# A change to a kernel

A Trainium2 kernel in Tile. Each change is traced through the code before it is run; then its result is given, and at the end why.

## The inputs

From the reference program:

~~~python
D_MODEL = 1024
BATCH = 1
SEQ = 2048
DEPTH = 1
EXPAND = 2
D_MIX = EXPAND * D_MODEL
D_CONV = D_MIX // 2
D_LRU = D_MIX - D_CONV
N_CONV_HEADS = 8
N_LRU_HEADS = 16
LRU_HEAD_DIM = D_LRU // N_LRU_HEADS
SHORT_CONV_WIDTH = 3
LRU_CONV_WIDTH = 4
RG_LRU_C = 8.0
RMS_EPS = 1e-6
IN_COLS = 4 * D_CONV + 2 * D_LRU
kernel_name = "hymba_shortconv_rglru_hybrid"
_drawn_inputs = setup_inputs
def setup_inputs(seed: int = 0) -> dict:
    key = jax.random.key(seed)
    ks = jax.random.split(key, 16)
    f32 = jnp.float32
    x = jax.random.normal(ks[0], (BATCH, SEQ, D_MODEL), f32)
    ln_g = 1.0 + 0.02 * jax.random.normal(ks[1], (D_MODEL,), f32)
    w_in = jax.random.normal(ks[2], (D_MODEL, IN_COLS), f32) * D_MODEL ** -0.5
    conv_w = jax.random.normal(ks[3], (SHORT_CONV_WIDTH, D_CONV), f32) * SHORT_CONV_WIDTH ** -0.5
    lru_conv_w = jax.random.normal(ks[4], (LRU_CONV_WIDTH, D_LRU), f32) * LRU_CONV_WIDTH ** -0.5
    lru_conv_b = 0.02 * jax.random.normal(ks[5], (D_LRU,), f32)
    w_a = jax.random.normal(ks[6], (N_LRU_HEADS, LRU_HEAD_DIM, LRU_HEAD_DIM), f32) * LRU_HEAD_DIM ** -0.5
    b_a = 0.02 * jax.random.normal(ks[7], (D_LRU,), f32)
    w_i = jax.random.normal(ks[8], (N_LRU_HEADS, LRU_HEAD_DIM, LRU_HEAD_DIM), f32) * LRU_HEAD_DIM ** -0.5
    b_i = 0.02 * jax.random.normal(ks[9], (D_LRU,), f32)
    a_init = jax.random.uniform(ks[10], (D_LRU,), f32, minval=0.9, maxval=0.999)
    lam = jnp.log(a_init) - jnp.log1p(-a_init)
    conv_out_g = 1.0 + 0.02 * jax.random.normal(ks[11], (D_CONV,), f32)
    lru_out_g = 1.0 + 0.02 * jax.random.normal(ks[12], (D_LRU,), f32)
    w_out = jax.random.normal(ks[13], (D_MIX, D_MODEL), f32) * D_MIX ** -0.5
    final_g = 1.0 + 0.02 * jax.random.normal(ks[14], (D_MODEL,), f32)
    return {"x": x, "ln_g": ln_g, "w_in": w_in, "conv_w": conv_w,
            "lru_conv_w": lru_conv_w, "lru_conv_b": lru_conv_b,
            "w_a": w_a, "b_a": b_a, "w_i": w_i, "b_i": b_i, "lam": lam,
            "conv_out_g": conv_out_g, "lru_out_g": lru_out_g,
            "w_out": w_out, "final_g": final_g}
def setup_inputs(seed=0):
    import zlib
    import numpy as np
    out = dict(_drawn_inputs(seed))
    spreads = {}
    factors = {'ln_g': 2.87,
     'b_a': 8.0,
     'b_i': 8.0,
     'conv_out_g': 32.34,
     'lru_out_g': 32.691,
     'final_g': 8.26,
     'lru_conv_b': 3.058}
    for name, (base, spread) in spreads.items():
        noise = np.random.default_rng([zlib.crc32(name.encode()), seed]).standard_normal(out[name].shape)
        drawn = base * np.exp(spread * noise) if base else spread * noise
        out[name] = __import__('jax').numpy.asarray(drawn.astype(out[name].dtype))
    for name, factor in factors.items():
        out[name] = (out[name] * factor).astype(out[name].dtype)
    return out
~~~

## The kernel

This version passes the check below. Parts that the changes do not touch are left out, as marked.

~~~python
from contextlib import ExitStack
import numpy as np
import concourse.bass as bass
import concourse.bacc as bacc
import concourse.tile as tile
from concourse import mybir
from concourse.bass_utils import run_bass_kernel_spmd
from concourse.masks import make_identity
from concourse._compat import with_exitstack
F32 = mybir.dt.float32
F32R = mybir.dt.float32r
AF = mybir.ActivationFunctionType
ALU = mybir.AluOpType
P = 128
D = 1024
S = 2048
C = 512
NC = S // C
NB = C // P
KT = D // P
EPS = 1e-6
PE = mybir.EngineType.PE
R = 32
NR = 3 * R
LN_G, CW, LW, LB, BA, BI, CG, LG = 0, 8, 32, 64, 72, 80, 88, 96
NPAR = 104
GB, GC, GX, GG, GLX, GLG = 0, 8, 16, 24, 32, 40
@with_exitstack
def hymba_kernel(ctx: ExitStack, tc: tile.TileContext, x, xt, w_in, par, lamc, w_gate, w_out, final_g, out):
    nc = tc.nc
    tp_ = ctx.enter_context(tc.tile_pool(name="tset", bufs=1))
    sp = ctx.enter_context(tc.tile_pool(name="sset", bufs=7))
    rawp = ctx.enter_context(tc.tile_pool(name="rawp", bufs=8))
    work = ctx.enter_context(tc.tile_pool(name="work", bufs=1))
    const = ctx.enter_context(tc.tile_pool(name="const", bufs=1))
    small = ctx.enter_context(tc.tile_pool(name="small", bufs=1))
    psu = ctx.enter_context(tc.tile_pool(name="psu", bufs=5, space=bass.MemoryType.PSUM))
    pss = ctx.enter_context(tc.tile_pool(name="pss", bufs=2, space=bass.MemoryType.PSUM))
    psn = ctx.enter_context(tc.tile_pool(name="psn", bufs=1, space=bass.MemoryType.PSUM))
    dram = ctx.enter_context(tc.tile_pool(name="dram", bufs=1, space=bass.MemoryType.DRAM))
    yd = [dram.tile([NB, P, 2 * KT, P], F32, name=f"yd{c}") for c in range(NC)]
    rsd = [dram.tile([2, NB, 3 * KT, P], F32, name=f"rsd{h}") for h in range(2)]
    rsx = [dram.tile([NB, P], F32, name=f"rsx{c}") for c in range(2)]
    xnd = [dram.tile([KT, P, C], F32, name=f"xnd{c}") for c in range(2)]
    sd = [dram.tile([7, P, 2, C], F32, name=f"sd{n}") for n in range(3 * KT)]
    so = {(ph, m): dram.tile([7, P, 2, C], F32, name=f"so{ph}{m}") for ph in range(2) for m in range(NB)}
    td = {(t, j): dram.tile([4, P, C], F32, name=f"td{t}{j}") for t in (2, 3) for j in range(NB)}
    od = [dram.tile([P, D], F32, name=f"od{b}") for b in range(S // P)]
    def wt(tag, name, n=2 * C, dt=F32, bufs=1):
        return work.tile([P, n], dt, tag=tag, bufs=bufs, name=name)
    IG, O2, HL = 2, 2, 4
    def piece(name):
        return rawp.tile([P, C], F32, tag="raw", name=name)
    def aux(name):
        return small.tile([P, C], F32, tag="aux", bufs=4, name=name)
    lam = const.tile([P, KT], F32, name="lam")
# ... lines 57 to 62 left out
    pt = const.tile([P, NPAR], F32, name="pt")
    nc.scalar.dma_start(pt, par)
    ident = const.tile([P, P], F32, name="ident")
    make_identity(nc, ident)
    eps = const.tile([P, 1], F32, name="eps")
    nc.vector.memset(eps, EPS)
    warm = const.tile([P, 1], F32, name="warm")
    nc.scalar.activation(out=warm, in_=eps, func=AF.Exp)
    sel = [const.tile([P, NR], F32R, name=f"sel{n}") for n in range(2)]
# ... lines 72 to 79 left out
    inv_hd = const.tile([NR, 1], F32, name="inv_hd")
    nc.vector.memset(inv_hd[:2 * R], 1.0 / 64)
    nc.vector.memset(inv_hd[2 * R:], 1.0 / 128)
    hx = const.tile([P, KT, 4], F32, name="hx")
    hp = const.tile([P, KT, 2], F32, name="hp")
    hl = const.tile([P, KT], F32, name="hl")
    klam = const.tile([P, KT], F32, name="klam")
    nklam = const.tile([P, KT], F32, name="nklam")
    def make_klam():
        w = [small.tile([P, KT], F32, tag=f"kl{j}", name="kl") for j in range(4)]
        neg, s, s2, acc = w
        nc.vector.tensor_scalar(out=neg, in0=lam, scalar1=-1.0, scalar2=None, op0=ALU.mult)
        nc.vector.tensor_tensor(out=s, in0=lam, in1=neg, op=ALU.min)
        nc.scalar.activation(out=s, in_=s, func=AF.Exp)
        nc.scalar.activation(out=warm, in_=eps, func=AF.Sqrt)
        return lambda: klam_rest(neg, s, s2, acc)
# ... lines 96 to 114 left out
    work_on = [None]
    def at(slots, *fs):
        if slots == 0:
            for f in fs:
                f()
        else:
            due.append([slots, fs])
    def tick():
        for item in due:
            item[0] -= 1
        now = [item for item in due if item[0] <= 0]
        due[:] = [item for item in due if item[0] > 0]
        for item in now:
            for f in item[1]:
                f()
        if work_on[0] is not None and next(work_on[0], 0) == 0:
            work_on[0] = None
    def tt(out, a, b, op, eng=None):
        (eng or nc.vector).tensor_tensor(out=out, in0=a, in1=b, op=op)
    def low(v, hl, eng=None):
        tt(hl[1], v, hl[0].bitcast(F32), ALU.subtract, eng)
    def s_tile(dst, i):
        t = sp.tile([P, 2, C], F32R, tag="s", name="s")
        dst[i] = (t[:, 0, :], t[:, 1, :])
        return t
    def s_plan(n, r, dst):
        a11, a12, a21, a22 = r
        t, tiles = {}, {}
        def add(i):
            if i == 2:
                t[2] = aux("s1")
                tt(t[2], a21, a22, ALU.add)
            elif i == 1:
                t[1] = aux("s2")
                tt(t[1], t[2], a11, ALU.subtract)
            elif i == 3:
                tt(a21, a11, a21, ALU.subtract)
            else:
                tt(t[1], a12, t[1], ALU.subtract)
        def val(i):
            return {0: a11, 1: t.get(1), 2: t.get(2), 3: a21, 4: a12, 5: t.get(1), 6: a22}[i]
        def hi(i):
            tiles[i] = s_tile(dst, i)
            nc.scalar.copy(dst[i][0], val(i))
        def lo(i, eng=None):
            low(val(i), dst[i], eng)
            if PLAIN <= n < 3 * KT:
                at(3 if eng else 2, lambda: nc.sync.dma_start(sd[n][i], tiles[i].bitcast(F32)))
        g = nc.gpsimd if PLAIN < n < 3 * KT else None
        return [lambda: (add(2), add(1)),
                lambda: (hi(0), lo(0, g), add(3)),
# ... lines 166 to 171 left out
    PLAIN = 3
    ORDER = (0, 1, 3, 2, 4, 5, 6)
    AFTER = (0, 4, 5, 1, 3, 2, 6)
    BLOCKS = (1, 3, 0, 2)
    def s_loads(src, dst, order=ORDER, at_=ORDER):
        def one(i, q):
            tile_ = s_tile(dst, i)
            nc.sync.dma_start(tile_.bitcast(F32), src[q])
        return [lambda: None] + [lambda i=i, q=q: one(i, q) for i, q in zip(order, at_)]
    home = {i: i for i in range(7)}
    def t_tile(i, j):
        hi = tp_.tile([P, C], F32R, tag=f"th{home[i]}{j}", name="th")
        lo = tp_.tile([P, C], F32R, tag=f"tl{home[i]}{j}", name="tl")
        return hi, lo
    class TPrep:
        def __init__(self, j, r, dst):
            self.j, self.r, self.dst, self.t = j, r, dst, {}
        def val(self, i):
            b11, b12, b21, b22 = (self.r.get(n) for n in range(4))
            return {0: b11, 1: self.t.get(1), 2: self.t.get(2), 3: b12, 4: b21, 5: b22,
                    6: self.t.get(1)}[i]
        def hi(self, i, v=None):
            self.dst[i, self.j] = hl = t_tile(i, self.j)
            nc.scalar.copy(hl[0], self.val(i) if v is None else v)
        def lo(self, i, eng=None, v=None):
            low(self.val(i) if v is None else v, self.dst[i, self.j], eng)
    steps = [(kind, 0, k) for k in range(KT) for kind in "lab"]
    steps += [(kind, 1, k) for kind, k in zip("lablab", (0, 1, 1, 1, 0, 0))]
# ... lines 200 to 202 left out
    X_LATE = (0, 1)
    cols = {"l": (GLX, GLG), "a": (GC, GX), "b": (GB, GG)}
    def set_of(n):
        kind, h, _ = steps[n]
        return h + (2 if kind == "o" else 0)
    def opens(n):
        return n > 0 and set_of(n) != set_of(n - 1)
    def load_z(h, m, zr, wait):
        r = [piece("raw") for _ in range(4)]
        fs = []
        for i in range(2):
            c, b = divmod(2 * m + i, NB)
# ... lines 215 to 218 left out
            def norms(dst, k0, n):
                dst = dst.rearrange("p (k t) -> p k t", k=n)
                if h == 1:
                    nc.sync.dma_start(dst, rs_[b:b + 1, k0:k0 + n, :].broadcast_to((P, n, P)))
                else:
                    for w in range(2):
                        nc.sync.dma_start(dst[w * 64:w * 64 + 64], rs_[b:b + 1, k0 + w * KT:k0 + w * KT + n, :]
                                          .broadcast_to((64, n, P)))
            for q in range(2):
# ... lines 228 to 235 left out
                zq = zq.rearrange("p (k t) -> p k t", k=NB)
                fs.append(lambda zz=zz, zq=zq: tt(zz, zz, zq, ALU.mult))
        if wait is not None:
            for i in range(2):
                at(max(wait + i, 1), *fs[2 * i:2 * i + 2])
        return r, fs
    def load_s(n, d=2):
        kind, h, k = steps[n]
        if kind == "o":
            return load_z(h, k, True, d)[0]
        r = [piece("raw") for _ in range(4)]
        r[1], r[2] = r[2], r[1]
        for i in range(2):
            for q in range(2):
                nc.sync.dma_start(r[2 * i + q], w_in[cols[kind][i] + k, q])
        return r
    hlc = [0]
    def hl_tile(name, n=1):
        hlc[0] += n
        return [wt("hl", name, dt=F32R, bufs=HL) for _ in range(n)]
    def hl_done(n):
        hlc[0] -= n
    place = [0]
    made = set()
    def may():
        p = place[0]
        if 8 <= p <= 12:
            return False
        return hlc[0] < (2 if p >= 20 or p <= 2 else 4)
    def w_blocks(t, j):
        k = j + (3 - t) * KT
        return [w_out[(k + i * NB) * P:(k + i * NB + 1) * P, q * C:(q + 1) * C]
                for i in range(2) for q in range(2)]
    def jobs():
        tjobs = [(t, j) for t in (2, 3) for j in range(NB)]
        for ph, m in ((0, 0), (0, 1), (1, 2), (1, 3)):
            (a11, a12, a21, a22), fs = load_z(ph, m, False, None)
            yield from (None,) * 4
            for f in fs[:2]:
                f()
            yield
            for f in fs[2:]:
                f()
            yield
            if m % 2:
                x_ = aux("s3")
                tt(x_, a11, a21, ALU.subtract)
                tt(a21, a21, a22, ALU.add)
            b = {}
            def blocks():
                if tjobs:
                    b[0] = tjobs.pop(0)
                    b[1] = [piece("traw") for _ in range(4)]
                    for p, src in zip(b[1], w_blocks(*b[0])):
                        nc.sync.dma_start(p, src)
            def sums():
                if b:
                    b11, b12, b21, b22 = b[1]
                    tt(b11, b12, b11, ALU.subtract)
                    tt(b12, b22, b12, ALU.subtract)
            def more():
                if b:
                    b11, b12, b21, b22 = b[1]
                    tt(b22, b22, b11, ALU.subtract)
                    tt(b21, b21, b22, ALU.subtract)
                    to = td[b[0]]
                    at(1, lambda: [nc.sync.dma_start(to[n], v) for n, v in enumerate((b22, b11, b12, b21))])
                    b.clear()
# ... lines 304 to 312 left out
            for n, (i, v, after) in enumerate(items):
# ... lines 314 to 318 left out
                t, = hl_tile("so")
                nc.scalar.copy(t[:, 0:C], v)
                def prev(t=t, i=i, v=v, after=after, dst=so[ph, m]):
                    tt(t[:, C:2 * C], v, t[:, 0:C].bitcast(F32), ALU.subtract)
                    after()
                    at(2, lambda: nc.sync.dma_start(
                        dst[i], t.bitcast(F32).rearrange("p (h c) -> p h c", h=2)))
                    at(3, lambda: hl_done(1))
# ... lines 327 to 340 left out
    class Change:
        def __init__(self, t, dst):
            self.t, self.dst, self.r = t, dst, {}
            old = dict(home)
            for i, was in ((5, 0), (4, 1), (0, 3), (7, 2), (3, 4), (1, 5), (2, 6), (6, 2)):
                home[i] = old[was]
            self.order = [(i, j) for i in (5, 4, 0, 7) for j in range(NB)]
            self.loaded = self.split = 0
        def slot(self, q):
            (self.of_x if self.t == 1 else self.of_w)(q)
        def cut(self, todo):
            for i, j in todo:
                if (i, j) not in self.dst:
                    self.dst[i, j] = t_tile(i, j)
                nc.scalar.copy(self.dst[i, j][0], self.r[i, j])
            for i, j in todo:
                low(self.r[i, j], self.dst[i, j])
        def get(self, i, j, dst):
            b = (0, None, None, None, 2, 3, None, 1)[i]
            self.r[i, j] = dst
            nc.sync.dma_start(dst, xnd[b % 2][j + b // 2 * NB])
        def pair(self, j):
            t2 = wt("hl", "traw", bufs=HL)
            self.get(0, j, t2[:, 0:C])
            self.get(7, j, t2[:, C:2 * C])
        def sums(self, j):
            b11, b12, b21, b22 = (self.r[i, j] for i in (0, 7, 4, 5))
            tt(b11, b12, b11, ALU.subtract)
            tt(b12, b22, b12, ALU.subtract)
            tt(b22, b22, b11, ALU.subtract)
            tt(b21, b21, b22, ALU.subtract)
            for i, v in ((2, b11), (3, b12), (1, b22), (6, b21)):
                self.r[i, j] = v
        def of_x(self, q):
            if q == -4:
                for j in range(NB):
                    self.get(5, j, piece("traw"))
            if q == 0:
                self.pair(0)
                self.pair(1)
            if q == 3:
                for j in range(NB):
                    self.get(4, j, piece("traw"))
                self.pair(2)
                self.pair(3)
            if 9 <= q <= 12:
                self.sums(q - 9)
            self.cut({1: ((5, 0), (5, 1)), 2: ((5, 2), (5, 3)), 4: ((0, 0), (0, 1)), 5: ((4, 0), (4, 1)),
                      6: ((4, 2), (4, 3)), 7: ((0, 2), (0, 3)), 8: ((7, 0), (7, 1)), 9: ((7, 2), (7, 3)),
                      11: ((1, 0),), 12: ((1, 1),), 13: ((1, 2), (1, 3)), 14: ((3, 0), (3, 1)),
                      15: ((3, 2), (3, 3)), 16: ((2, 0), (2, 1)), 17: ((2, 2), (2, 3)),
                      18: ((6, 0),), 19: ((6, 1),), 20: ((6, 2),), 21: ((6, 3),)}.get(q, ()))
        def of_w(self, q):
            if q == -3:
# ... lines 395 to 399 left out
                self.load(min(16, self.split + 6))
            if q in (6, 7, 9, 15):
                self.place((3, 1, 2, 6)[(6, 7, 9, 15).index(q)])
            self.cut({11: ((3, 0), (3, 1)), 12: ((3, 2), (3, 3)), 13: ((1, 0), (1, 1)), 14: ((1, 2), (1, 3)),
                      15: ((2, 0), (2, 1)), 16: ((2, 2), (2, 3)), 18: ((6, 0), (6, 1)),
                      19: ((6, 2), (6, 3))}.get(q, ()))
        def place(self, i):
            for j in range(NB):
                th, tl = self.dst[i, j] = t_tile(i, j)
                self.r[i, j] = tl.bitcast(F32)
                nc.sync.dma_start(self.r[i, j], td[self.t, j][(1, 2, 3, 6).index(i)])
        def load(self, n):
            for i, j in self.order[self.loaded:n]:
                b = {0: 0, 7: 1, 4: 2, 5: 3}[i]
                self.r[i, j] = piece("traw")
                nc.sync.dma_start(self.r[i, j], w_blocks(self.t, j)[b])
            self.loaded = max(n, self.loaded)
    rs0 = [small.tile([P, NB], F32, tag="rs4", bufs=2, name="rs0") for _ in range(2)]
    ss0 = [small.tile([P, NB], F32, tag="ss4", bufs=2, name="ss0") for _ in range(2)]
    def square(b):
        ss = ss0[b // NB][:, b % NB:b % NB + 1]
        if b in (1, 3):
            nc.vector.scalar_tensor_tensor(out=x0[b], in0=x0[b], scalar=1.0, in1=x0[b],
                                           op0=ALU.mult, op1=ALU.mult, accum_out=ss)
        else:
            out = x0[b] if b < NB else sp.tile([P, D], F32, tag="s", name="junk")
            nc.scalar.activation(out=out, in_=x0[b], func=AF.Square, accum_out=ss)
    def root(c, bs=slice(0, NB)):
        nc.scalar.activation(out=rs0[c][:, bs], in_=ss0[c][:, bs], func=AF.Sqrt, scale=1.0 / D, bias=eps)
        nc.vector.reciprocal(out=rs0[c][:, bs], in_=rs0[c][:, bs])
    rsb = {}
    def spread(c):
        rsb[c] = pss.tile([P, C], F32, tag="s", name="rsb")
        for b in range(NB):
            nc.tensor.transpose(rsb[c][:, b * P:(b + 1) * P],
                                rs0[c][:, b:b + 1].broadcast_to((P, P)), ident)
    def scaled_t(c, kt, dst):
        nc.vector.scalar_tensor_tensor(out=dst, in0=dst, scalar=pt[:, LN_G + kt:LN_G + kt + 1], in1=rsb[c],
                                       op0=ALU.mult, op1=ALU.mult)
    spun = [None]
    def spin(n):
        if spun[0] is None:
            spun[0] = psn.tile([P, 2 * KT * R], F32, tag="sums", name="spin")
        for _ in range(n):
            nc.tensor.transpose(spun[0][:, 0:P], ident, ident)
    def turn(kt, dst):
        tp = psu.tile([P, C], F32, tag="u", name="tp")
        for b in range(NB):
            nc.tensor.transpose(tp[:, b * P:(b + 1) * P], x0[NB + b][:, kt * P:(kt + 1) * P], ident)
        nc.scalar.activation(out=dst, in_=tp, func=AF.Copy, scale=pt[:, LN_G + kt:LN_G + kt + 1])
    def second_half():
        rs = [small.tile([P, NB], F32, tag="rs4", bufs=2, name="rs4") for _ in range(2)]
        def rows(c, b, ss):
            t = wt("hl", "xrow", bufs=HL)
            r0 = ((2 + c) * NB + b) * P
            nc.sync.dma_start(t, x[r0:r0 + P, :])
            at(3, lambda: nc.scalar.activation(out=t, in_=t, func=AF.Square, accum_out=ss[:, b:b + 1]))
        def root(c, ss):
            nc.scalar.activation(out=rs[c], in_=ss, func=AF.Sqrt, scale=1.0 / D, bias=eps)
            at(1, lambda: nc.vector.reciprocal(out=rs[c], in_=rs[c]))
            at(3, lambda: nc.sync.dma_start(rsx[c].rearrange("b p -> p b"), rs[c]))
        def cols(c, kt):
            t2 = wt("hl", "xcol", bufs=HL)
            rb, t = t2[:, 0:C], t2[:, C:2 * C]
            nc.sync.dma_start(rb.rearrange("p (b q) -> p b q", b=NB),
                              rsx[c].rearrange("(o b) p -> o b p", o=1).broadcast_to((P, NB, P)))
            nc.sync.dma_start(t, xt[kt * P:(kt + 1) * P, (2 + c) * C:(3 + c) * C])
            at(3, lambda: nc.vector.scalar_tensor_tensor(
                out=t, in0=t, scalar=pt[:, LN_G + kt:LN_G + kt + 1], in1=rb,
                op0=ALU.mult, op1=ALU.mult))
            at(5, lambda: nc.sync.dma_start(xnd[c][kt], t))
        free = [21 * k + s + 2 for k in range(KT) for s in (2, 15, 17, 20) if 21 * k + s > 20]
        ss = [small.tile([P, NB], F32, tag="ss4", bufs=2, name="ss4") for _ in range(2)]
        for c in range(2):
            for b in range(NB):
                at(free.pop(0) - 7, lambda c=c, b=b: rows(c, b, ss[c]))
            at(free[0] - 6, lambda c=c: root(c, ss[c]))
        for c in range(2):
            for kt in range(KT):
                at(free.pop(1) - 7, lambda c=c, kt=kt: cols(c, kt))
    normed = [False, False]
    sums, summed = [None], [0]
    def head_norms(h):
        sm_ = sums[0]
        rt, = hl_tile("rt")
        rh, rl = rt[:, 0:C], rt[:, C:2 * C]
        d = 2 if h else 0
        at(6 + d, lambda: hl_done(1))
        v = {}
        def split():
            nc.scalar.copy(rh, sm_)
            tt(rl, sm_, rh.bitcast(F32), ALU.subtract)
        def add():
            v["ps"] = pss.tile([P, C], F32, tag="s", name="norm_ps")[:NR, 0:KT * R]
            parts = [(n, q) for n in range(2) for q in (rh, rl)]
            for m, (n, q) in enumerate(parts):
                nc.tensor.matmul(v["ps"], sel[n], q[:, (1 - n) * KT * R:(2 - n) * KT * R],
                                 start=m == 0, stop=m == 3)
        def root():
            v["rs"] = aux("hn")[:NR, 0:KT * R]
            nc.vector.transpose(v["rs"], v["ps"])
            nc.scalar.activation(out=v["rs"], in_=v["rs"], func=AF.Sqrt, scale=inv_hd, bias=eps[:NR])
        def store():
            for w in range(3):
                k0 = (w + 1) % 3 * KT
                for q in range(4):
                    p0 = w * R + q * 8
                    nc.sync.dma_start(
                        rsd[h].rearrange("i b k t -> (i b) k t")[:, k0:k0 + KT, q * R:(q + 1) * R],
                        v["rs"][p0:p0 + 8].rearrange("p (k r) -> p k r", k=KT))
            normed[h] = True
        split()
        at(3 + d, add)
        at(4 + d, root)
        at(5 + d, lambda: nc.vector.reciprocal(out=v["rs"], in_=v["rs"]))
        at(5 + d, store)
    def head_sums(h, kt, y):
        if summed[0] == 0:
            sums[0] = psn.tile([P, 2 * KT * R], F32, tag="sums", name="sums")
        nc.vector.tensor_reduce(out=sums[0][:, kt * R:(kt + 1) * R].rearrange("p (q b) -> p q b", q=4),
                                in_=y.rearrange("p (b q a) -> p q b a", q=4, a=R),
                                axis=mybir.AxisListType.X, op=ALU.add, apply_transpose=True)
        summed[0] += 1
        if summed[0] == 2 * KT:
            summed[0] = 0
            at(0 if h else 7, lambda: head_norms(h))
    def finish(d0, h, kt, y, sil, gain):
        def f1():
            nc.vector.scalar_tensor_tensor(out=sil, in0=y, scalar=gain, in1=sil,
                                           op0=ALU.mult, op1=ALU.mult)
        def store():
            for i in range(2):
                nc.sync.dma_start(yd[2 * h + i][:, :, kt, :].rearrange("b p t -> p b t"),
                                  sil[:, i * C:(i + 1) * C].rearrange("p (b t) -> p b t", b=NB))
        at(d0, f1)
        at(d0 + (1 if kt == KT and h == 0 else 2), store)
        at(d0 + 2, lambda: nc.scalar.activation(out=y, in_=y, func=AF.Square))
        at(d0 + 3, lambda: head_sums(h, kt, y))
    def silu(g, late=0):
        sg = [None]
        def f1():
            sg[0] = wt("ig", "sg", bufs=IG)
            nc.scalar.activation(out=sg[0], in_=g, func=AF.Sigmoid)
        at(2 + late, f1)
        at(4 + late, lambda: tt(g, g, sg[0], ALU.mult, nc.gpsimd))
    def load_gate_w(k):
        bd = aux("bd")[:, 0:2 * P].rearrange("p (h m) -> p h m", h=2)
        bh = small.tile([P, 2, P], F32R, tag="bh", name="bh")
        bl = small.tile([P, 2, P], F32R, tag="bl", name="bl")
        nc.sync.dma_start(bd, w_gate[k])
        def part():
            nc.gpsimd.tensor_scalar(out=bh, in0=bd, scalar1=1.0, scalar2=0.0, op0=ALU.mult, op1=ALU.add)
            nc.gpsimd.tensor_tensor(out=bl, in0=bd, in1=bh.bitcast(F32), op=ALU.subtract)
        at(3, part)
        return bh, bl
    LO, HI = slice(0, 64), slice(64, P)
    N2 = 2 * C
    def lru(h, k, late=0, early=0):
# ... lines 558 to 561 left out
        else:
            nc.scalar.copy(o1[:, 0:4], hx[:, k, :])
        v = {}
        lw = [pt[:, LW + 8 * j + k:LW + 8 * j + k + 1] for j in range(4)]
        def c0():
            v["u"] = wt("u", "u")
            nc.scalar.activation(out=v["u"], in_=o1[:, 1:1 + N2], func=AF.Identity, scale=lw[0],
                                 bias=pt[:, LB + k:LB + k + 1])
        def cj(j):
            nc.vector.scalar_tensor_tensor(out=v["u"], in0=o1[:, 1 + j:1 + j + N2], scalar=lw[j],
                                           in1=v["u"], op0=ALU.mult, op1=ALU.add)
        def keep():
            if h == 0:
                nc.scalar.copy(hx[:, k, :], o1[:, N2:N2 + 4])
        def sth():
            v["st"] = st = hl_tile("st", 2)
            at(6, lambda: hl_done(2))
            for j, hi in enumerate((LO, HI)):
                nc.scalar.copy(st[j][hi], v["u"][hi])
        def stl():
            st = v["st"]
            for j, (hi, lo) in enumerate(((LO, HI), (HI, LO))):
                tt(st[j][lo], v["u"][hi], st[j][hi].bitcast(F32), ALU.subtract)
        def gates(i):
            sl = slice(i * C, (i + 1) * C)
            if i == 0:
                v["r"], v["i"] = wt("r", "r"), wt("ig", "i", bufs=IG)
            v["ps"] = ps = []
            for j in range(2):
                ps.append(pss.tile([P, C], F32, tag="s", name="gate"))
                for n in range(2):
                    nc.tensor.matmul(ps[j], v["gw"][n][:, j, :], v["st"][j][:, sl],
                                     start=(n == 0), stop=(n == 1))
        def sigs(i):
            sl = slice(i * C, (i + 1) * C)
            for j, (hi, lo) in enumerate(((LO, HI), (HI, LO))):
                for g_, src, bias in ((v["r"], hi, BA), (v["i"], lo, BI)):
                    nc.scalar.activation(out=g_[hi, sl], in_=v["ps"][j][src], func=AF.Sigmoid,
                                         bias=pt[src, bias + k:bias + k + 1])
        def s0():
            tt(v["u"], v["i"], v["u"], ALU.mult)
        def s1():
            v["T"] = wt("ig", "T", bufs=IG)
            nc.scalar.activation(out=v["T"], in_=v["r"], func=AF.Tanh, scale=nklam[:, k:k + 1])
        def s1b():
            nc.scalar.activation(out=v["r"], in_=v["r"], func=AF.Exp, scale=klam[:, k:k + 1])
        def s2():
            nc.scalar.activation(out=v["T"], in_=v["T"], func=AF.Sqrt)
        def s3():
            nc.vector.scalar_tensor_tensor(out=v["u"], in0=v["r"], scalar=1.0, in1=v["u"],
                                           op0=ALU.add, op1=ALU.mult)
        def s4():
            tt(v["u"], v["T"], v["u"], ALU.mult)
        def s5():
            r = v["r"]
            init = 0.0 if h == 0 else hl[:, k:k + 1]
            nc.vector.tensor_tensor_scan(out=r, data0=r, data1=v["u"], initial=init,
                                         op0=ALU.mult, op1=ALU.add)
            if h == 0:
                nc.vector.tensor_copy(hl[:, k:k + 1], r[:, N2 - 1:N2])
        def out_():
            finish(0, h, KT + k, v["r"], g, pt[:, LG + k:LG + k + 1])
        def gw():
            v["gw"] = load_gate_w(k)
        def put(which, bank, other):
            dst = {11: o1[:, 4:4 + C], 12: o1[:, 4 + C:4 + N2], 21: g[:, 0:C], 22: g[:, C:N2]}[which]
            combine(dst, bank, other)
            if which == 12:
                at(1, c0)
                at(2, lambda: cj(1), lambda: cj(2), keep, gw)
                at(3, lambda: cj(3))
                for slots, *fs in ((5 - early, sth), (6 - early, stl), (8, lambda: gates(0)), (9 - h, lambda: sigs(0)),
                                   (10, lambda: gates(1)), (11 - h, lambda: sigs(1)), (12, s1, s0),
                                   (13, s1b), (14, s2, s3), (15, s4), (16, s5), (17, out_)):
                    at(slots + late, *fs)
            if which == 21:
                silu(g, late)
        return put
    def combine(dst, bank, other):
        if other is None:
            nc.scalar.copy(dst, bank)
        else:
            tt(dst, bank, other, ALU.add)
    tcur = {}
    def conv_a(h, k):
        p = wt("o1", "p", n=N2 + 4)
        xx = {}
        if h == 0:
            at(4, lambda: nc.gpsimd.memset(p[:, 2:4], 0.0))
        else:
            at(4, lambda: nc.scalar.copy(p[:, 2:4], hp[:, k, :]))
        cw = [pt[:, CW + 8 * j + k:CW + 8 * j + k + 1] for j in range(3)]
        def m1():
            tcur["t"] = wt("t", "t")
            nc.scalar.activation(out=tcur["t"], in_=p[:, 2:2 + N2], func=AF.Copy, scale=cw[0])
        def mj(j):
            nc.vector.scalar_tensor_tensor(out=tcur["t"], in0=p[:, 2 + j:2 + j + N2], scalar=cw[j],
                                           in1=tcur["t"], op0=ALU.mult, op1=ALU.add)
        def keep():
            if h == 0:
                nc.scalar.copy(hp[:, k, :], p[:, 2 + N2:4 + N2])
        def put(which, bank, other):
            if which in (11, 12):
                combine(p[:, 4:4 + C] if which == 11 else p[:, 4 + C:4 + N2], bank, other)
            else:
                xx[which] = aux("xx")
                combine(xx[which], bank, other)
            if which == 12:
                at(1, lambda: tt(p[:, 4 + C:4 + N2], p[:, 4 + C:4 + N2], xx[22], ALU.mult))
            if which == 21:
                tt(p[:, 4:4 + C], p[:, 4:4 + C], xx[21], ALU.mult)
                at(1, m1)
                at(2, lambda: mj(1), lambda: mj(2), keep)
        return put
    def conv_b(h, k):
        g = wt("o2", "gb", bufs=O2)
        def put(which, bank, other):
            t = tcur["t"]
            if which == 11 and other is None:
                tt(t[:, 0:C], bank, t[:, 0:C], ALU.mult)
            elif which == 11:
                tt(other, bank, other, ALU.add)
                tt(t[:, 0:C], other, t[:, 0:C], ALU.mult)
            elif which == 12 and other is None:
                tt(t[:, C:N2], bank, t[:, C:N2], ALU.mult)
            elif which == 12:
                tt(other, bank, other, ALU.add)
                tt(t[:, C:N2], other, t[:, C:N2], ALU.mult)
            else:
                combine(g[:, 0:C] if which == 21 else g[:, C:N2], bank, other)
            if which == 21:
                silu(g)
                finish(5 if h and k == KT - 1 else 6, h, k, t, g, pt[:, CG + k:CG + k + 1])
        return put
    fg = [None]
    sm_u2, sm_q1 = [None], [None]
    def outp(ph, m):
        ob = [wt("hl", "ob", bufs=HL) for _ in range(2)]
        xr = {}
        if ph == 1 and m == 2:
            fg[0] = wt("t", "fg")
            nc.sync.dma_start(fg[0], final_g.rearrange("(o d) -> o d", o=1).broadcast_to((P, D)))
        def load(i):
            tb = 2 * m + i
            xr[i] = wt("ig", "xr", bufs=IG) if i == 0 else wt("o2", "xr", bufs=O2)
            nc.sync.dma_start(xr[i], x[tb * P:(tb + 1) * P, :] if ph == 0 else od[tb])
        def row(i):
            xo = wt("o1", "xo", n=N2 + 4)[:, 0:D]
            tb = 2 * m + i
            nc.sync.dma_start(xo, x[tb * P:(tb + 1) * P, :])
            return lambda: tt(xr[i], xr[i], xo, ALU.add)
        def rows(first, i):
            load(i)
            first.append(row(i))
# ... lines 716 to 726 left out
        def fin(i):
# ... lines 728 to 735 left out
            ss = small.tile([P, 2], F32, tag="ss", bufs=4, name="ss")
            rs = small.tile([P, 1], F32, tag="rs", bufs=4, name="rs")
            def f1():
                nc.scalar.activation(out=xr[i], in_=ob[i], func=AF.Square, accum_out=rs)
                nc.scalar.activation(out=rs, in_=rs, func=AF.Sqrt, scale=1.0 / D, bias=eps)
            def f2():
                nc.vector.reciprocal(out=rs, in_=rs)
                nc.vector.scalar_tensor_tensor(out=ob[i], in0=ob[i], scalar=rs, in1=fg[0],
                                               op0=ALU.mult, op1=ALU.mult)
            def f3():
                nc.sync.dma_start(out[tb * P:(tb + 1) * P, :], ob[i])
# ... lines 747 to 750 left out
        def put(which, bank, other):
            i, d = which // 10 - 1, which % 10 - 1
            combine(ob[i][:, d * C:(d + 1) * C], bank, other)
            if which == 12:
                fin(0)
            if which == 21:
                fin(1)
        half = [slice(d * C, (d + 1) * C) for d in range(2)]
        sq = [small.tile([P, 4], F32, tag="sq", bufs=2, name="sq") for _ in range(2)] if last else None
        def square(i, d, n):
            nc.scalar.activation(out=xr[i][:, half[d]], in_=ob[i][:, half[d]], func=AF.Square,
                                 accum_out=sq[i][:, n:n + 1])
        def bias(i):
            nc.vector.tensor_scalar(out=sq[i][:, 1:2], in0=sq[i][:, 0:1], scalar1=1.0 / D, scalar2=EPS,
                                    op0=ALU.mult, op1=ALU.add)
        def root(i):
            rs = sq[i][:, 3:4]
            nc.scalar.activation(out=rs, in_=sq[i][:, 2:3], func=AF.Sqrt, scale=1.0 / D, bias=sq[i][:, 1:2])
            nc.vector.reciprocal(out=rs, in_=rs)
        def store(i, d, eng):
            tb = 2 * m + i
            eng.dma_start(out[tb * P:(tb + 1) * P, half[d]], ob[i][:, half[d]])
        def scaled(i, d):
            nc.vector.scalar_tensor_tensor(out=ob[i][:, half[d]], in0=ob[i][:, half[d]], scalar=sq[i][:, 3:4],
                                           in1=fg[0][:, half[d]], op0=ALU.mult, op1=ALU.mult)
            store(i, d, nc.sync)
# ... lines 777 to 802 left out
    def mm(bank, S_, T_, i, j, start, stop, more=False, k=None):
        sh, sl = S_[i]
        th, tl = T_[i if k is None else k, j]
        js = slice(j * P, (j + 1) * P)
        for n, (a, b) in enumerate(((sh, th), (sh, tl), (sl, th))):
            nc.tensor.matmul(bank, a[:, js], b, start=start and n == 0, stop=stop and n == 2,
                             skip_group_check=more)
    def bank(s=False):
        if s:
            return pss.tile([P, C], F32, tag="s", name="bank")
        return psu.tile([P, C], F32, tag="u", name="bank")
    def sm(tag):
        return small.tile([P, C], F32, tag=tag, name=tag)
    N = len(steps)
    T = {}
# ... lines 818 to 835 left out
    def prep(n, s):
        if n < N:
            plan[n][s]()
    ENG = mybir.EngineType
    g = nc.gpsimd
    with tc.manual_schedule(engines={ENG.PE, ENG.Activation, ENG.DVE, ENG.Pool, ENG.SP}):
        spin(50)
        klam_ = make_klam()
        tr = [{} for _ in range(NB)]
        raw0 = [wt("hl", "traw", bufs=HL) for _ in range(NB)]
        for j in range(NB):
            for i in range(2):
                tr[j][2 * i] = raw0[j][:, i * C:(i + 1) * C]
            for n, tag in ((1, "tl6"), (3, "th6")):
                tr[j][n] = tp_.tile([P, C], F32, tag=f"{tag}{j}", name="traw")
        def get_xt(j):
            nc.sync.dma_start(raw0[j].rearrange("p (i t) -> p i t", i=2),
                              xt.rearrange("(i k p) t -> k p i t", i=2, p=P)[j, :, :, 0:C])
        def get_row(b):
            nc.sync.dma_start(x0[b], x[b * P:(b + 1) * P, :])
# ... lines 856 to 869 left out
        for j in range(NB):
            nc.sync.dma_start(tr[j][1], xt[j * P:(j + 1) * P, C:2 * C])
            if j == 0:
                Wr.append(load_s(1))
        Sp = [{} for _ in range(PLAIN)]
        S0 = {}
        def s_hi(m, i, cast=None):
            t = s_tile(Sp[m], i)
            if m == 0:
                S0[i] = t
            if cast is None:
                nc.scalar.copy(Sp[m][i][0], Wr[m][i])
            else:
                cast(out=Sp[m][i][0], in_=Wr[m][i])
        def s_lo(m, i, eng=None):
            low(Wr[m][i], Sp[m][i], eng)
        Tp = [TPrep(j, tr[j], T) for j in range(NB)]
        def first(j):
            for i in range(2):
                scaled_t(0, j + i * NB, tr[j][2 * i])
        for b in range(NB):
            square(b)
# ... lines 892 to 900 left out
        s_lo(0, 1)
        s_hi(0, 2)
        s_lo(0, 2, g)
        Tp[0].lo(4)
        s_hi(0, 3)
        s_lo(0, 3)
        c11, c21 = bank(), bank()
        def rows(*bs):
            for b in bs:
                square(b)
            n0, n1 = bs[0] - NB, bs[-1] - NB + 1
            root(1, slice(n0, n1))
            for b in bs:
                nc.vector.tensor_scalar(out=x0[b][:, C:], in0=x0[b][:, C:], scalar1=rs0[1][:, b - NB:b - NB + 1],
                                        scalar2=None, op0=ALU.mult)
        for j in range(NB):
            if j + 1 < NB:
                first(j + 1)
                for i in (0, 4):
                    Tp[j + 1].hi(i)
                Tp[j + 1].lo(0)
                Tp[j + 1].lo(4, g)
            if j:
                rows(*((4,), (5,), (6, 7))[j - 1])
            for cc, aa in ((c11, 0), (c21, 2)):
                mm(cc, Sp[0], T, aa, j, j == 0, False, k=0)
                mm(cc, Sp[0], T, aa + 1, j, False, j == NB - 1, k=4)
        def second(j):
            scaled_t(1, j, tr[j][1])
            turn(j + NB, tr[j][3])
            B12 = T[3, j] = t_tile(3, j)
            nc.scalar.copy(B12[0], tr[j][1])
            Tp[j].hi(5)
            low(tr[j][1], B12)
            Tp[j].lo(5, g)
        spread(1)
        second(0)
        c12, c22 = bank(), bank()
        for j in range(NB):
            if j + 1 < NB:
                second(j + 1)
                s_hi(1, j)
                s_lo(1, j)
            if j == 2:
                put = lru(0, 0, 3, 3)
                put(11, c11, None)
                put(21, c21, None)
            for cc, aa in ((c12, 0), (c22, 2)):
                mm(cc, Sp[0], T, aa, j, j == 0, False, k=3)
                mm(cc, Sp[0], T, aa + 1, j, False, j == NB - 1, k=5)
        Wr.append(load_s(2))
        for i in range(4):
            nc.sync.dma_start(sd[0][i], S0[i].bitcast(F32))
        put(22, c22, None)
        put(12, c12, None)
        s_hi(1, 3)
        s_lo(1, 3)
        klam_()
        second_half()
        bits = []
        def bit(j):
            b11, b12, b21, b22 = (tr[j][n] for n in range(4))
            def copy(i, v):
                T[i, j] = t_tile(i, j)
                nc.scalar.copy(T[i, j][0], v)
            return [lambda: tt(b11, b12, b11, ALU.subtract),
                    lambda: (copy(2, b11), tt(b12, b22, b12, ALU.subtract)),
                    lambda: (tt(b22, b22, b11, ALU.subtract), low(b11, T[2, j])),
                    lambda: (copy(1, b22), last(j), low(b22, T[1, j]))]
        t6 = {}
        def last(j):
            t6[j] = aux("t6") if j == 3 else sm(("q1", "u2", "rr")[j])
            tt(t6[j], tr[j][2], tr[j][3], ALU.subtract)
        for j in range(NB):
            bits += bit(j)
        def do_bits(n):
            for f in bits[:n]:
                f()
            del bits[:n]
        def plain(m, order, after):
            cc = {}
            for s, which in enumerate(order):
                cc[which] = bank()
                aa, (ku, kl) = (0, 2)[which // 10 - 1], ((0, 4), (3, 5))[which % 10 - 1]
                for part in range(2):
                    tick()
                    after(2 * s + part)
                    for j in range(NB):
                        mm(cc[which], Sp[m], T, aa + part, j, part == 0 and j == 0,
                           part == 1 and j == NB - 1, k=(ku, kl)[part])
                yield which, cc[which]
        def after1(s):
            i = {2: 2, 3: 3, 5: 0, 7: 1}.get(s)
            if i is not None:
                s_hi(2, i)
            do_bits(2)
            if i is not None:
                s_lo(2, i)
        put = conv_a(0, 0)
        kept = {}
        for which, b in plain(1, (11, 12, 22, 21), after1):
            if which == 12:
                kept[12] = b
            else:
                put(which, b, None)
            if which == 22:
                put(12, kept[12], None)
        load_next(3)
        def after2(s):
            do_bits(2)
            if s in (1, 2, 3, 4, 6, 7):
                prep(3, (0, 1, 2, 3, 0, 4, 5)[s - 1])
            if s >= 4:
                j = s - 4
                for i, v in ((3, tr[j][1]), (6, t6[j])):
                    T[i, j] = t_tile(i, j)
                    nc.scalar.copy(T[i, j][0], v)
                for i, v in ((3, tr[j][1]), (6, t6[j])):
                    low(v, T[i, j])
        put = conv_b(0, 0)
        for which, b in plain(2, (22, 12, 11, 21), after2):
            put(which, b, None)
        load_next(4)
        pend = None
        for n in range(PLAIN, N):
            kind, h, k = steps[n]
            S_ = Sn[n]
            last = n + 1 == N
            new = not last and set_of(n + 1) != set_of(n)
            soon = n + 2 < N and set_of(n + 2) != set_of(n + 1)
            put = lru(h, k, 2) if opens(n) and kind == "l" else consumer[kind](h, k)
            if n == 3 * KT + 6:
                work_on[0] = jobs()
            if opens(n):
                cc = {}
                for s, (which, i, t) in enumerate(((12, 1, 5), (22, 3, 5), (11, 1, 4), (21, 3, 4),
                                                   (11, 0, 0), (12, 0, 7), (22, 2, 7), (21, 2, 0))):
                    tick()
                    change.slot(8 + s)
                    if s in (0, 3, 4, 6):
                        prep(n + 1, (3, 4, 5, 6)[(0, 3, 4, 6).index(s)])
                    first = which not in cc
                    if first:
                        cc[which] = bank()
                    for j in range(NB):
                        mm(cc[which], S_, T, i, j, first and j == 0, not first and j == NB - 1, k=t)
                    if not first:
                        put(which, cc[which], None)
                    if s == 4:
                        load_next(n + 2, 4)
                continue
            late = opens(n - 1)
            bk = {}
            slots = (0, 6) + ORDER[1:] if not late else AFTER
            for s in range(6 if late else 8 if new or last else 7):
                i = slots[s]
                place[0] = {"l": 0, "a": 7, "b": 14}.get(kind, 0) + s
                tick()
                if soon and s == 3:
                    T2 = {}
                    change = Change(set_of(n + 2), T2)
                if soon and s > 3:
                    change.slot(s - 8)
                if new:
                    change.slot(s)
                if late:
                    change.slot(16 + s)
                    if s == 0:
                        prep(n, 7)
                elif n > 0 and opens(n - 2):
                    if s == 0:
                        prep(n, 5)
                        prep(n, 6)
                    elif s == 2:
                        prep(n, 7)
                elif s == 0:
                    prep(n, 6)
                elif s == 2:
                    prep(n, 7)
                if new and s > 0:
                    if s in (1, 3, 4, 5):
                        prep(n + 1, (1, 3, 4, 5).index(s) + 1)
                    elif s > 5:
                        prep(n + 2, s - 5)
                elif s > 0:
                    prep(n + 1, s - 1)
                if s == 3:
                    load_next(n + 2, 3 if late else 4)
                if s == 1 and not late:
                    if pend is not None:
                        S6, B, put0, u20 = pend
                        alone = B is None
                        if alone:
                            B = bank()
                        for j in range(NB):
                            mm(B, S6, T, 6, j, alone and j == 0, j == NB - 1, not alone)
                        put0(21, B, u20)
                        pend = None
                    continue
                b = {0: "A", 1: "A", 2: "A", 5: "D" if late else "A", 3: "B", 6: "B", 4: "C"}[i]
                first = b not in bk
                if first:
                    bk[b] = bank()
                for j in range(NB):
                    mm(bk[b], S_, T, i, j, first and j == 0, j == NB - 1, not first)
                if i == 0:
                    q1 = sm_q1[0] = sm("q1")
                    nc.scalar.copy(q1, bk["A"])
                elif i == 1:
                    u2 = sm_u2[0] = sm(("u2", "rr")[n % 2])
                    nc.scalar.copy(u2, bk["A"])
                elif i == 2:
                    rr = sm(("rr", "u2")[n % 2])
                    nc.scalar.copy(rr, bk["A"])
                    put(22, bk["B"], rr)
                    if late:
                        put(12, bk["D"], rr)
                elif i == 4:
                    put(11, bk["C"], q1)
                elif i == 5 and not late:
                    put(12, bk["A"], None)
                elif i == 6:
                    put(21, bk["B"], u2)
            if new:
                T = T2
            elif not last:
                pend = (S_, bk["B"], put, u2)
        while due:
            tick()
_OUT_SHAPE = (1, S, D)
def _columns(a):
    a = np.asarray(a).reshape(-1, KT, P)
    return a.transpose(2, 0, 1).reshape(P, -1)
def kernel(**inputs):
# ... lines 1135 to 1157 left out
    for name, v in host.items():
        v = np.ascontiguousarray(v)
        arrays[f"in_{name}_dram"] = v
        args.append(nc.dram_tensor(f"in_{name}_dram", v.shape, mybir.dt.from_np(v.dtype),
                                   kind="ExternalInput").ap())
    args.append(nc.dram_tensor("out_0_dram", (S, D), F32, kind="ExternalOutput").ap())
# ... lines 1164 to 1168 left out
~~~

## The check

Each version is built for the chip and then run in the instruction-level simulator with its race detector on. The run must end, and the outputs must be finite and agree with the reference within bounds. A version can fail by a data race, a semaphore race, a deadlock, NaN or inf, wrong values, a read of memory that it has not written, or a refusal by the build. The simulator fills memory that was never written with NaN and refuses most reads of bytes that still belong to an earlier tile. Tile gives a tile its slot at its first write; tiles of one tag take their slots in the order in which the code first writes them, while other ready work may be reordered; a deadlock over slots is found when the kernel is built.

## Change 1, to the kernel above

~~~diff
--- before.py
+++ after.py
@@ -633,7 +633,7 @@
                 for slots, *fs in ((5 - early, sth), (6 - early, stl), (8, lambda: gates(0)), (9 - h, lambda: sigs(0)),
                                    (10, lambda: gates(1)), (11 - h, lambda: sigs(1)), (12, s1, s0),
                                    (13, s1b), (14, s2, s3), (15, s4), (16, s5), (17, out_)):
-                    at(slots + late, *fs)
+                    at(slots + late + (early if slots >= 12 else 0), *fs)
             if which == 21:
                 silu(g, late)
         return put
~~~

### Trace

1. There is one hunk, in `lru.put`, branch `which == 12`. Callbacks with `slots >= 12` (s1/s0, s1b, s2/s3, s4, s5, out_) are delayed by `early`. They touch the work tags "u", "r" and "ig", the gate tile `g`, `hl[:, k]`, and everything `finish` queues. No shape, index, PSUM tile or explicit semaphore changes.

2. Which calls are affected? The only printed call with `early` is `put = lru(0, 0, 3, 3)`; `opens(n)` uses `lru(h, k, 2)`, and the rest use `early=0`. So only head block (0,0) moves.

3. Tick count. `put(12, c12, None)` comes before the first `tick()`. `plain(1, ...)` ticks four times two, which is 1..8, and `plain(2, ...)` is 9..16. Step n=3 is `("l", 0, 1)` with seven slots, ticks 17..23. Step n=4 begins at tick 24.
   Old times: s1/s0 15, s1b 16, s2/s3 17, s4 18, s5 19, out_ 20.
   New times: 18, 19, 20, 21, 22, 23. sth and stl (both 5), gates and sigs (11..14) do not move.

4. Does tag "u" (bufs 1) survive? At n=3 `slots` is (0, 6, 1, 3, 2, 4, 5, 6). Index 5 is at s=6, so `put(12, ...)` follows tick 23 and the new `c0` runs at tick 24. The old u is last read by `s5` at tick 22. It closes, with two ticks left.

5. Does tag "r" survive? Old r is read by Square at 25 and by `head_sums` at 26. The next r is first written by `sigs(0)` at 23+9=32. Closed.

6. Does tag "ig" (bufs 2) survive? lru 0's sg is done at tick 7. i is written from tick 12 and now last read by `s0` at 18; T is first written by `s1` at 18 and last read by `s4` at 21. conv_b's `put(21)` follows tick 16, so its sg is first written at 18 as well, wanting i's slot. The `(12, s1, s0)` item was queued long before conv_b's silu item and `due` keeps its order, so s0 precedes that Sigmoid in the code. The Sigmoid on ScalarE waits for s0 on VectorE, which depends on nothing later. The next sg is at tick 27 (lru 1's `put(21)` follows tick 25). Closed.

7. Is `hl[:, 0]` or `klam` disturbed? `s5` writes hl at tick 22, and the h=1 reader is far later. Closed.

8. The gate tile `g`. Its allocation is in left-out lines of lru. The printed siblings are `g = wt("o2", "gb", bufs=O2)` in conv_b with `O2 = 2`, so tag "o2" is the natural reading, though not seen.
   Tile one is lru 0's g, first written by `put(21, c21, None)` before tick 1. Tile two is gb, first written by `put(22)` in plain(2), after tick 10. Tile three is lru 1's g, first written by `put(22, bk["B"], rr)`, where i==2, s=4, just after tick 21.

9. When is lru 0's g finished? `out_` calls `finish(0, ...)`: f1 reads and writes `sil` in the same tick, and the store comes at `d0 + (1 if kt == KT and h == 0 else 2)`, one tick later.
   Old: f1 at 20, store in tick 21, just ahead of tile three's first write. The kt == KT special case fits exactly this boundary, which supports a shared two-slot tag.
   New: f1 at 23, store at 24, both after that first write.

10. Could gb's slot serve instead? conv_b's `put(21)` follows tick 16, and `finish(6, ...)` gives f1 at 22 and store at 24. Both slots are still live at tick 21.

11. The wait. `combine(g[:, C:N2], bank, other)` is a `tt` on VectorE. Under `tc.manual_schedule` with DVE listed, VectorE keeps code order. That add needs a slot; freeing lru 0's slot needs f1, a VectorE `scalar_tensor_tensor` placed two ticks later on the same queue, plus its store. gb's slot likewise needs a later VectorE f1 at tick 22. The add therefore waits on instructions queued behind itself. A separate tag with one slot would block the same way; only an unprinted larger allocation would avoid it.

12. Weighing: u, r, ig and hl all close. The remaining fault is a circular slot wait on g, the same on every schedule, and found when the kernel is built, before any value is computed. Slot tracking rules out a silent overwrite, so a race or wrong values would not come first. The forecast is a deadlock, with residual doubt only from the unseen allocation of g.

Verdict before the run: it deadlocks (chance of passing: 5 in 100).

### Result

The version deadlocked.

~~~text
DeadlockException: Deadlock detected!
Tile gl_997 (needed by I-1100, InstTensorTensor from kernel.py::133) is waiting for a slot of tag 'o2' of pool 'work' (bufs=2); all of that tag's slots are held by gb_801, gl_527.
If the tiles on a line above must be live at the same time, raise bufs= for their tag or give some of them another tag.
  line 1164, in kernel: with tile.TileContext(nc) as tc:
~~~

## Trying a fix

Steps 8 to 11 found it: `gl_997` needs an 'o2' slot (bufs=2) at I-1100; `gl_527` awaits the delayed f1, `gb_801` its own. The repair must restore `out_` to tick 20; capping the sum does so, keeps the earlier delays and takes no SBUF.

~~~diff
--- before.py
+++ after.py
@@ -634,5 +634,5 @@
                                    (10, lambda: gates(1)), (11 - h, lambda: sigs(1)), (12, s1, s0),
                                    (13, s1b), (14, s2, s3), (15, s4), (16, s5), (17, out_)):
-                    at(slots + late + (early if slots >= 12 else 0), *fs)
+                    at(min(slots + (early if slots >= 12 else 0), 17) + late, *fs)
             if which == 21:
                 silu(g, late)
~~~

For `lru(0, 0, 3, 3)` the tail now runs at ticks 18, 19, 20, 20, 20, 20, in queued order, so `s5` precedes `out_`. Then `finish` starts at tick 20 and stores at 21, ahead of the third gate's first write, as in the passing kernel. Calls with `early` 0 never exceed 17. The new load is four callbacks in one tick, each using only earlier results. Tag "ig" still has `s0` before the next Sigmoid, leaving little doubt. Chance of passing: 94 in 100.

The patched version passed the check.

The pass confirms that having `out_` at tick 20 again breaks the cycle; no chip ran it. The fault is cured without added order. Only `out_` loses its whole delay; `s4` keeps two ticks and `s5` one. "The repair must restore `out_` to tick 20" is unproven, since no other tick was tried. "four callbacks in one tick" is false: `s2`, `s3`, `s4`, `s5` and `out_` make five.

## Why change 1 failed

A tile takes its slot at its first write, as the stated slot behaviour has it, and a write cannot wait for a slot that only work behind it on the same engine's queue can free. Before the change the order of the code protected the gate tiles: the old gate's multiply in tick 20 and its store in tick 21 stand ahead of the third gate's first write, which follows later in tick 21.

On a chip. The build stops while the instructions are being ordered, so no program exists and nothing reaches a chip.

The trace in hindsight. The forecast was right, with the reported cause. Steps 9 to 11 decided it.

Step 3 is false at "sth and stl (both 5)": `sth` is 5−3+3 = 5, but `stl` is 6−3+3 = 6. The change moves neither, so nothing rests on it.

Step 8 inferred the gate's tag and slot count from conv_b, because the allocation in lru is left out; the message settles both. Steps 4 to 7 close the other tags by count at the ticks of the change. The build stopped before those were run, and the patched version has `s4`, `s5` and `out_` earlier, so its pass does not test them as they stood.

To carry over. When a callback that last uses a tile is delayed under a manual schedule, count the tick of its last use and its store against the first write of the tile that reuses the slot. Include the other tiles of that tag, and check whether the releasing instruction, or anything that it waits for, stands behind the waiting write on that write's engine.
